# A change to a kernel

A Trainium2 kernel in raw Bass. Each change is traced through the code before it is run; then its result is given, and at the end why.

## The inputs

From the reference program:

~~~python
D_MODEL = 1024
BATCH = 1
SEQ = 512
DEPTH = 1
N_MIXERS = 2
RMS_EPS = 1e-6
DN_HEAD_DIM = 128
DN_HEADS = D_MODEL // DN_HEAD_DIM
DN_WIDTH = DN_HEADS * DN_HEAD_DIM
DN_CONV = 4
DN_CHUNK = 64
DN_IN = 4 * DN_WIDTH + 2 * DN_HEADS
SWA_HEAD_DIM = 64
SWA_HEADS = D_MODEL // SWA_HEAD_DIM
SWA_KV_HEADS = SWA_HEADS // 8
SWA_GROUP = SWA_HEADS // SWA_KV_HEADS
SWA_QKV = (SWA_HEADS + 2 * SWA_KV_HEADS) * SWA_HEAD_DIM
WINDOW = 128
SWA_BLOCK = WINDOW
NUM_BUCKETS = 32
MAX_DISTANCE = 128
D_FF = 4 * D_MODEL
N_DN_LAYERS = (DEPTH + N_MIXERS - 1) // N_MIXERS
N_SWA_LAYERS = DEPTH // N_MIXERS
NSA_HEADS = 8
NSA_KV_GROUPS = 2
NSA_HPG = NSA_HEADS // NSA_KV_GROUPS
NSA_HEAD_DIM = 64
NSA_WIDTH = NSA_HEADS * NSA_HEAD_DIM
NSA_KV_WIDTH = NSA_KV_GROUPS * NSA_HEAD_DIM
CMP_BLOCK = 32
CMP_STRIDE = 16
CMP_HIDDEN = 128
SLC_BLOCK = 64
SLC_TOPK = 16
WINDOW_2 = 512
N_BRANCH = 3
FORCED_SCORE = 1.0e4
MLA_HEADS = 8
MLA_NOPE_DIM = 64
MLA_ROPE_DIM = 32
MLA_V_DIM = 64
Q_BLOCK = 128
def setup_inputs(seed=0):
    out = dict(first_inputs(seed))
    for name, value in second_inputs(seed + 1).items():
        if name != "x":
            out[name + "_2"] = value
    return out
def setup_inputs(seed=0):
    import zlib
    import numpy as np
    out = dict(_drawn_inputs(seed))
    spreads = {}
    factors = {'norm_mix': 2.87,
     'norm_mlp': 3.322,
     'norm_final': 3.005,
     'dn_norm_w': 4.762,
     'ada_b_2': 8.0,
     'norm_g_2': 8.0,
     'cmp_pos_2': 8.0,
     'cmp_k_w1_2': 7.184,
     'cmp_k_w2_2': 6.742,
     'q_norm_g_2': 8.0,
     'w_q_up_2': 3.256,
     'kv_norm_g_2': 8.0,
     'final_norm_g_2': 2.818}
    for name, (base, spread) in spreads.items():
        noise = np.random.default_rng([zlib.crc32(name.encode()), seed]).standard_normal(out[name].shape)
        drawn = base * np.exp(spread * noise) if base else spread * noise
        out[name] = __import__('jax').numpy.asarray(drawn.astype(out[name].dtype))
    for name, factor in factors.items():
        out[name] = (out[name] * factor).astype(out[name].dtype)
    return out
~~~

## The kernel

This version passes the check below. Parts that the changes do not touch are left out, as marked.

~~~python
import itertools
from contextlib import ExitStack
import numpy as np
import concourse.bass as bass
from concourse import mybir
P = 128
D = 1024
T = 512
KT = D // P
CH = T // P
H = 8
FF = 4 * D
QUARTERS = FF // D
EPS = 1e-6
F_A = 4
BLK = 32
NBLK = P // BLK
# ... lines 18 to 26 left out
MN, MR = 64, 32
MD = MN + MR
CMP_BLOCK, CMP_STRIDE, CMP_HID = 32, 16, 128
# ... lines 30 to 40 left out
CMP_HALF = CMP_BLOCK // 2
# ... lines 42 to 44 left out
FILLS = ["q1", "kc", "vc", "q2", "q3", "cq0", "cq1", "ckv"] + [f"z{u}" for u in range(KT)]
UNITS2 = ["ks", "vs", "q0", "gk", "kw", "vw"] + FILLS + [f"o{part}{m}" for part in "AB" for m in range(KT)] + ["oC", "oD"]
N2 = {name: U_TWO + n for n, name in enumerate(UNITS2)}
BANK2 = {name: 6 if name == "q0" else n % 2 for name, n in N2.items()}
UNIT_KS = {"oA": KH, "oB": 2, "oC": KT, "oD": KT}
# ... lines 50 to 62 left out
HOOKS = unit_hooks()
assert len(HOOKS) == len(FILLS)
UNIT_READER = {name: (("dve", f"sum {name}") if name[0] == "o" else ("dve", name[0] + " " + name[1]) if name[0] == "z"
                      else ("act", f"ev {name}")) for name in UNITS2}
AUXU = ["ks", "vs", "q0", "gk", "kw", "vw", "q1", "q2", "q3"]
# ... lines 68 to 73 stand in the diff
        "rotate kc": ("dve", "kc sin"), "block scores 0": ("dve", "scaled 0"),
        "block scores 1": ("dve", "scaled 1"), "latent sums": ("dve", "latent base"), "block turned 0": ("act", "ev block 0"),
        "block turned 1": ("act", "ev block 1"), "latent root 0": ("dve", "cq 1"), "latent root 1": ("dve", "ckv"),
        "block values 0": ("dve", "block out 0"), "block values 1": ("dve", "block out 1"),
        "block values 2": ("dve", "block out 2"), "block values 3": ("dve", "block out 3")}
JOBS.update({"q rope 0": ("act", "ev q rope 0"),
             "q up 0": ("act", "ev q up 0"), "k up 0": ("act", "ev k up 0")})
JOBS.update({f"latent values {_c}": ("act", f"latent values {_c}") for _c in range(CH)})
JOBS.update({"q up 1": ("act", "ev q up 1"), "k up 1": ("act", "ev k up 1"),
             "q rope 1": ("act", "ev q rope 1"), "turned 4": ("dve", "mixed 4"),
             "q up 2": ("act", "ev q up 2"), "k up 2": ("act", "ev k up 2"), "turned 5": ("dve", "mixed 5"),
             "q up 3": ("act", "ev q up 3"), "k up 3": ("act", "ev k up 3"), "turned 6": ("dve", "mixed 6")})
ROPE_STEP, PAIR_STEP = (54, 71), (60, 67, 76, 84)
JOBS[f"turned {KT - 1} 0"] = ("dve", f"mixed {KT - 1} 0")
TWO_PI = 6.28125, 0.0019350051879882812, 3.0199159819567e-07
MAGIC = 1.5 * 2.0 ** 23
DN_ORDER = (["gates"] + [f"k{h}" for h in range(H)] + ["q0", "v0"] + [f"z{h}" for h in range(H)]
            + [f"{n}{h}" for h in range(1, H) for n in "qv"])
UNIT = {name: n for n, name in enumerate(DN_ORDER)}
CONVS = [name for name in DN_ORDER if name[0] in "qkv"]
CONV = {name: n for n, name in enumerate(CONVS)}
assert len(DN_ORDER) == DN_UNITS
def side_by_side(parts):
    cols, at, blocks = {}, 0, []
    for name, block in parts.items():
# ... lines 99 to 101 left out
    return np.ascontiguousarray(np.concatenate(blocks, axis=1).astype(np.float32)), cols
def shape_constants():
    i = np.arange(P)
    parts = {}
    parts["ident"] = np.eye(P)
    parts["mean"] = np.full((P, P), 1.0 / D)
    parts["ones"] = np.ones((P, P))
    parts["eps"] = np.tile(np.array([[EPS] * 4 + [EPS * EPS] * 4]), (P, 1))
    parts["upto"] = (i[:, None] <= i[None, :]) * 1.0
    parts["after"] = (i[:, None] > i[None, :]) * 1.0
    parts["negup"] = np.where(i[:, None] <= i[None, :], 0.0, NEG)
    return side_by_side(parts)
def shape_constants_2():
    i = np.arange(P)
    parts = {}
    parts["causal"] = np.where(i[None, :] <= i[:, None], 0.0, NEG)
    blk, t = np.arange(NCP)[None, None, :], (np.arange(CH) * P)[None, :, None] + i[:, None, None]
    seen = (blk * CMP_STRIDE + CMP_BLOCK - 1 <= t) & (blk < NC)
# ... lines 120 to 125 stand in the diff
        f = np.array([inv[p % half] * (-1.0 if p % width < half else 1.0) for p in range(P)])
        parts[name] = f[:, None]
    return side_by_side(parts)
VEC_ROWS = {"norm_mlp": KT, "norm_final": KT, "norm_g_2": KT,
            "ada_b_2": 3 * KT, "q_norm_g_2": 2, "kv_norm_g_2": 1, "dn_norm_w": 1, "c_2": KT}
# ... lines 131 to 134 left out
def build(nc, A, out, const_cols, const2_cols):
    F32, F32R = mybir.dt.float32, mybir.dt.float32r
    ALU, ACT, AX = mybir.AluOpType, mybir.ActivationFunctionType, mybir.AxisListType
    ctx = ExitStack()
    with ctx:
# ... lines 140 to 142 left out
        def sb(name, shape, dt=F32):
            o = place[0]
            place[0] += ((int(np.prod(shape[1:])) * 4 + 31) // 32) * 32
# ... lines 146 to 152 left out
        K = {n: const[:, a:b] for n, (a, b) in const_cols.items()}
        vec = sb("vec", [P, NVEC])
        mod = sb("mod", [P, 4 * KT])
# ... lines 156 to 213 left out
        mod_w = sb("mod_w", [P, 3 * D])
        mod_acc = sb("mod_acc", [P, 3 * D])
# ... lines 216 to 224 left out
        raw = sb("raw", [P, 3, T])
# ... lines 226 to 230 left out
        K2 = {n: const2[:, a:b] for n, (a, b) in const2_cols.items()}
        table = sb("table", [P, 4, T])
# ... lines 233 to 249 left out
        gated_at = place[0]
        gated = sb("gated", [P, 2, T])
        kz[1] = at("kz1", [P, 2, T], F32, gated_at)
        rcos = sb("rcos", [P, T])
# ... lines 254 to 259 stand in the diff
        turn = at("turn", [P, 4, T], F32, w1_at)
        ang = at("ang", [P, 2, T], F32, w1_at + 4 * T * 4)
        pos_i = at("pos_i", [P, T], I32, w1_at + 6 * T * 4)
        xb = at("xb", [P, CMP_HALF, 2, NCP], F32, mlp_end)
        hid4 = at("hid4", [P, 2, 4, NCP], F32, w1_at)
# ... lines 265 to 269 left out
        kcT, vcT = (at(n, [P, T], F32, kv_at + b * T * 4) for b, n in enumerate(("kcT", "vcT")))
        csc = at("csc", [P, 2, T], F32, kv_at)
        wkn, wkv = (at(n, [P, QH, MN], F32, kv_at + b * QH * MN * 4) for b, n in enumerate(("wkn", "wkv")))
        wqn = at("wqn", [P, 2, QH, MN], F32, raw_at)
        wqr = at("wqr", [P, 2, 2, 4, MR], F32, raw_at + 2 * QH * MN * 4)
        qraw = [at("qraw0", [P, T], F32, w1_at + (CMP_HALF * CMP_HID + 2 * T) * 4), zth]
# ... lines 276 to 301 left out
        ps = ctx.enter_context(nc.psum_tensor("ps", [P, 8, T], F32))
        gc_rows = nc.dram_tensor("gc_rows", (H * CH, P), F32, kind="Internal").ap()
        low_blocks = nc.dram_tensor("low_blocks", (H, CH, NBLK, BLK * BLK), F32, kind="Internal").ap()
        inv_blocks = nc.dram_tensor("inv_blocks", (H, CH, NBLK, BLK * BLK), F32, kind="Internal").ap()
# ... lines 306 to 323 left out
        swap_in = [sem(f"swap_in{b}") for b in range(2)]
        tiles = range(KT)
        STEPS = {
            "pe": ["mlp sums", "mlp across", "modulation", "positions turned", "square sums 2", "root 2 across",
                "turn vs", "turn gate", "turn vw", "square sums 1",
                "root 1 across", "hidden k", "hidden v", "second layer", "rotate kc",
                "block scores 0", "block scores 1", "latent sums", "block turned 0", "block turned 1",
                "latent root 0", "latent root 1", "block values 0", "block values 1", "block values 2",
                "block values 3", "q rope 0", "q up 0", "k up 0", "latent values 0", "latent values 1",
                "latent values 2", "latent values 3", "q up 1", "k up 1", "turned 0", "turned 1", "turned 2",
                "turned 3", "q rope 1", "turned 4", "q up 2", "k up 2", "turned 5", "q up 3", "k up 3",
                "turned 6", "oC0", "oC1", "oC2", "oC3", "oC4", "oC5", "turned 7 0", "oC6", "oC7", "oD0 0", "oD1 0",
                "turned 7 1", "oD2 0", "oD3 0", "back 0 0", "oD4 0", "oD5 0", "back 1 0", "oD6 0", "oD7 0",
                "back 2 0", "oD0 1", "oD1 1", "back 3 0", "oD2 1", "oD3 1", "back 0 1", "oD4 1", "oD5 1", "back 1 1",
                "oD6 1", "oD7 1", "back 2 1", "back 3 1"],
            "act": ["mlp root", "mlp high 0", "mlp high 1", "mlp high 2", "mlp high 3", "mlp high 4", "mlp high 5",
                "mlp high 6", "mlp high 7", "tables", "gain root", "root 2", "h high 0", "h high 1", "h whole 1",
                "h high 2", "h high 3", "h whole 3", "h high 4", "h high 5", "h whole 5", "h high 6", "h high 7",
                "h whole 7", "ev vs", "ev ks", "ev q0", "ev gk", "ev kw", "gate tanh", "ev vw", "ev root 1", "ev q1",
                "ev kc", "ev vc", "tanh k", "ev q2", "tanh v", "ev q3", "ev cq0", "ev cq1", "square cq0",
                "square cq1", "ev ckv", "block exp", "square ckv", "z tanh 0", "ev block 0", "ev block 1",
                "z tanh 1", "z tanh 2", "z tanh 3", "ev q rope 0", "z tanh 4", "z tanh 5", "ev q up 0", "ev k up 0",
                "latent values 0", "z tanh 6", "latent values 1", "latent values 2", "latent values 3", "ev q up 1",
                "z tanh 7", "ev k up 1", "mix high 0", "mix high 1", "ev q rope 1", "mix high 2", "mix high 3",
                "ev q up 2", "mix high 4", "ev k up 2", "ev q up 3", "mix high 5", "ev k up 3", "mix high 6",
                "mix high 7 0", "root table", "mix high 7 1", "squares 0 0", "squares 0 1", "squares 1 0",
                "squares 1 1", "squares 2 0", "squares 2 1", "squares 3 0", "squares 3 1", "out root 0",
                "squares 0 2", "squares 0 3", "y 0", "squares 1 2", "squares 1 3", "y 1", "squares 2 2",
# ... lines 352 to 358 stand in the diff
                "post kw", "post vw", "x base", "x normed 0", "x normed 1", "x normed 2", "sin q1", "post q1",
                "x normed 3", "x normed 4", "x normed 5", "x normed 6", "x normed 7", "window k", "hidden k",
                "window v", "hidden v", "hidden v 4", "sin q2", "post q2", "kc", "block values", "kc cos", "kc sin",
                "kc rotated", "sin q3", "post q3", "scaled 0", "scaled 1", "max", "less max", "sum", "seen",
                "sum inv", "coef", "probs", "latent base q", "latent base", "z 0", "cq 0", "cq 1", "ckv",
                "block out 0", "z 1", "block out 1", "block out 2", "block out 3", "z 2", "z 3", "z 4", "sin up 0",
                "q ready 0", "q ready 1", "q ready 2", "z 5", "z 6", "q ready 3", "z 7", "mixed 0", "mixed 1",
                "mixed 2", "mixed 3", "sin up 1", "sum oA0", "mixed 4", "sum oA1", "q ready 4", "sum oA2",
                "q ready 5", "q ready 6", "sum oA3", "sum oA4", "q ready 7", "mixed 5", "sum oA5", "sum oA6",
# ... lines 368 to 370 left out
                "sum oD3 0", "sum oD4 0", "raw 0 0", "sum oD5 0", "sum oD6 0", "raw 1 0", "sum oD7 0", "sum oD0 1",
                "raw 2 0", "sum oD1 1", "row sums 0", "sum oD2 1", "sum oD3 1", "out inv 0", "y last 0", "sum oD4 1",
                "raw 0 1", "sum oD5 1", "y last 1", "sum oD6 1", "raw 1 1", "sum oD7 1", "raw 2 1", "row sums 1",
                "out inv 1", "y last 2", "y last 3", "y 3"],
            "pool": ["mlp low 1", "mlp low 3", "mlp low 5", "mlp low 7", "zero", "norm low 1", "norm low 3",
                "norm low 5", "norm low 7", "cos ks", "cos q0", "cos kr", "cos kw", "inv 1", "window zero", "cos q1",
                "cos q2", "block zero", "cos q3", "latent power", "key rows", "cos up 0", "mix low 0", "mix low 1",
                "cos up 1", "mix low 2", "mix low 3", "mix low 4", "mix low 5", "mix low 6"],
        }
        assert all(len(set(v)) == len(v) for v in STEPS.values())
        def step_count(who, name):
            return STEPS[who].index(name) + 1
# ... lines 383 to 390 left out
            def done(ins, name):
                assert STEPS[who][count[0]] == name, (who, STEPS[who][count[0]], name)
                count[0] += 1
                ins.then_inc(s[who + "_steps"], 1)
            return done
        def after(eng, who, name):
            eng.wait_ge(s[who + "_steps"], step_count(who, name))
# ... lines 398 to 408 left out
        BA_N = BA_LEAD + 16
# ... lines 410 to 431 left out
        def swapped(name):
            return (rsin, rs1)[SWAP_BUF[name]]
        def swap_count(name):
            return 16 * sum(SWAP_DMAS[m] for m in SWAPS[:SWAPS.index(name) + 1] if SWAP_BUF[m] == SWAP_BUF[name])
        def rope_rows(h):
            first = (1 - h % 2) * MN + h % 4 // 2 * MR
# ... lines 438 to 461 left out
        def _(sp):
            for c in range(CH):
                sp.dma_start(xn[:, c, :], A["x"][0, c * P:(c + 1) * P, :]).then_inc(x_in[c], 16)
            def load(n, slot, src, cols=P, ks=KT):
                if not isinstance(n, int) or n >= RING:
                    sp.wait_ge(s["w_lo"], n - RING + 1)
                sp.dma_start(stage[:, slot, 0:ks, 0:cols], src).then_inc(w_in[slot], 16)
            load(0, 0, w_in_T[:, :, FN - BA_LEAD:FN + 16], BA_N)
            load(1, 1, w_in_T[:, :, D:D + P])
            for name, r in VEC_ROWS.items():
                src = A[name]
                if len(src.shape) == 2:
                    src = src.rearrange("a c -> (a c)")
                sp.dma_start(rows[VEC_AT[name]:VEC_AT[name] + r, 0, :],
                             src.rearrange("(r p) -> r p", p=P)).then_inc(s["vec_in"], 16)
# ... lines 477 to 503 left out
            def blocks_to_low(heads, sem_in):
                for b in range(NBLK):
                    dst = low[b * BLK:(b + 1) * BLK, heads, :].rearrange("p h (c i) -> p (h c) i", c=CH)
                    src = inv_blocks[heads, :, b, :].rearrange("h c (r j) -> r (h c) j", j=BLK)
                    sp.dma_start(dst[:, :, b * BLK:(b + 1) * BLK], src).then_inc(sem_in, 16)
# ... lines 509 to 515 left out
            for n in range(5, DN_UNITS + KT):
# ... lines 517 to 527 left out
                if n - 10 == H - 1:
                    sp.wait_ge(s["low_out"], 16 * NBLK * H)
# ... lines 530 to 532 left out
                if n == 23:
                    sp.wait_ge(s["inv_step"], 2 * (BLK - 1))
                    first = CH * NBLK
                    inv_rows, blocks_out = inv_blocks.rearrange("h c b e -> (h c b) e"), blocks[:, :, :].rearrange("p r j -> p (r j)")
                    sp.dma_start(inv_rows[0:first], blocks_out[0:first]).then_inc(s["inv_out"], 16)
                    sp.wait_ge(s["inv_out"], 16)
                    blocks_to_low(slice(0, 1), s["inv_in0"])
                    sp.dma_start(inv_rows[first:], blocks_out[first:]).then_inc(s["inv_out1"], 16)
# ... lines 541 to 544 left out
            def mod_rows(kk):
                sp.wait_ge(s["mod_done"], kk * 3 + 3)
# ... lines 547 to 575 left out
            for m in range(KT):
                down_load(QUARTERS - 1, m)
            first_col = {"kc": AT_KC, "vc": AT_VC, "vs": AT_VS, "vw": AT_VW, "cq0": AT_CQ, "cq1": AT_CQ + P,
                         "ckv": AT_CKV, "ks": AT_KS, "kw": AT_KW}
            def load_two(name):
# ... lines 581 to 583 left out
                if name[0] == "q":
                    for half in range(2):
                        c = int(name[1]) * DK + half * 4 * DK
                        sp.dma_start(stage[:, slot, :, half * DK:(half + 1) * DK], w_in2_T[:, :, c:c + DK]).then_inc(w_in[slot], 16)
                elif name == "gk":
                    sp.dma_start(stage[:, slot, :, 0:MN], w_in2_T[:, :, AT_GATE:AT_GATE + MN]).then_inc(w_in[slot], 16)
                    sp.dma_start(stage[:, slot, :, MN:MD], w_in2_T[:, :, AT_KR:AT_KR + MR]).then_inc(w_in[slot], 16)
                elif name in ("oC", "oD"):
                    sp.dma_start(stage[:, slot, :, :].rearrange("p m c -> p (m c)"), w_out2_T[:, KH + 2 + (name == "oD"), :])\
                        .then_inc(w_in[slot], 16)
                elif name[0] == "o":
                    k0, m = {"A": 0, "B": KH}[name[1]], int(name[2])
                    ks = UNIT_KS[name[:2]]
                    sp.dma_start(stage[:, slot, 0:ks, :], w_out2_T[:, k0:k0 + ks, m * P:(m + 1) * P]).then_inc(w_in[slot], 16)
                else:
                    if name[0] == "z":
                        u = int(name[1])
                        c = AT_Z + u * P if u < 4 else AT_ZM + (u - 4) * P
# ... lines 602 to 609 stand in the diff
                        sp.dma_start(w1[w][:, :, :], A[f"cmp_{name1}_w1_2"][0].rearrange("(a p) h -> p a h", p=P))\
                            .then_inc(w1_in[w], 16)
                if name == "z5":
                    after(sp, "dve", "post q3")
                    w_q = A["w_q_up_2"][0].rearrange("(k p) (h c) -> k p h c", p=P, c=MD)
                    for k in range(2):
                        for g, odd in itertools.product(range(2), range(2)):
                            sp.dma_start(wqr[:, k, g, 2 - 2 * odd:4 - 2 * odd], w_q[k, :, 4 * g + odd:4 * g + 4:2, MN:])                                .then_inc(s["wq_in"], 16)
                    for k in range(2):
                        sp.dma_start(wqn[:, k], w_q[k, :, :, 0:MN]).then_inc(s["wq_in"], 16)
                if name == "z6":
                    after(sp, "pe", "block turned 1")
                    for part, dst in enumerate((wkn, wkv)):
                        sp.dma_start(dst[:, :, :], A["w_kv_up_2"][0].rearrange("r (h c) -> r h c", c=P)[:, :, part * MN:(part + 1) * MN])\
                            .then_inc(s["wv_in"], 16)
                if name == "z7":
                    after(sp, "pool", "key rows")
                    after(sp, "dve", "post kr")
                    for h in range(4):
                        sp.dma_start(km[rope_rows(h), h], krT[MN:MD, :]).then_inc(s["kr_in"], 16)
            after(sp, "pe", f"q up {QH // 2 - 1}")
            sp.dma_start(grow[:, :], A["final_norm_g_2"].unsqueeze(0).broadcast_to([P, D])).then_inc(s["grow_in"], 16)
            for c in range(CH):
                after(sp, "dve" if c == 3 else "act", f"y {c}")
                after(sp, "dve", f"y last {c}")
# ... lines 635 to 637 left out
        def _(act):
            def split_hi(n, slot, cols=P, ks=KT):
# ... lines 640 to 642 left out
                act.activation(whi[:, slot, 0:ks, 0:cols], stage[:, slot, 0:ks, 0:cols], ACT.Copy).then_inc(s["w_hi"], 1)
# ... lines 644 to 647 left out
            def root_diagonal(c):
                act.wait_ge(s["x_inv"], c + 1)
                act.activation(diag[:, c, :], K["ident"], ACT.Copy, scale=rtok[:, 1, c:c + 1]).then_inc(s["x_dg"], 1)
# ... lines 651 to 666 left out
            def tap0(name):
# ... lines 668 to 671 left out
                act.activation(acc[:, i % 2], ps[:, bank_of_unit(name), :], ACT.Copy,
                               scale=convw[:, 9 + "qkv".index(name[0]), h:h + 1]).then_inc(s["conv0"], 1)
# ... lines 674 to 740 left out
            for half in range(2):
                act.activation(ps[:, 6 + half, :], blocks_in[:, half * T:(half + 1) * T], ACT.Copy).then_inc(s["lb_ps"], 1)
# ... lines 743 to 783 left out
            def parts(g):
                act.wait_ge(s["inv_in0" if g == 0 else "inv_in1"], 16 * NBLK)
# ... lines 786 to 890 left out
            up_units(QUARTERS - 1)
            def split_two(name):
                n = N2[name]
                ks, cols = UNIT_KS[name[:2]] if name[0] == "o" else KT, MD if name == "gk" else P
                act.wait_ge(w_in[n % RING], loads(n) * 16)
                act.wait_ge(s["w_used"], n - RING + 1)
                act.activation(whi[:, n % RING, 0:ks, 0:cols], stage[:, n % RING, 0:ks, 0:cols], ACT.Copy).then_inc(s["w_hi"], 1)
            def ahead_of(name):
                return UNITS2[UNITS2.index(name) + RING]
            after(act, "act", "gain root")
            for m in range(KT):
                if m < KT - RING:
                    next_hi(U_MLP + (QUARTERS - 1) * 16 + KT + m, (U_MLP + m) % RING)
                elif m < KT - 1:
                    split_two(UNITS2[m - RING])
                act.wait_ge(s["res"], QUARTERS * KT + m + 1)
# ... lines 907 to 910 left out
            split_two(UNITS2[KT - 1 - RING])
            after(act, "dve", "mean 2")
            done(act.activation(nroot[:, 0:CH], xbase[:, 0:CH], ACT.Sqrt, bias=K["eps"][:, 4:5]), "root 2")
            for k in range(KT):
                after(act, "dve", f"h {k}")
# ... lines 916 to 929 stand in the diff
                n = N2[name]
                act.wait_ge(s["w_used"], n + 1)
                src = ps[:, BANK2[name], :]
                if name in ("kc", "vc"):
                    dst = (kcT if name == "kc" else vcT)[:, :]
                elif name[0] == "c":
                    dst = cn[:, ("cq0", "cq1", "ckv").index(name)]
                else:
                    x = AUXU.index(name)
                    if x >= 3:
                        last = AUXU[x - 3]
                        if last[0] == "v":
                            after(act, "pe", f"turn {last}")
                        else:
                            if last == "gk":
                                after(act, "pe", "turn gate")
                                last = "kr"
                            exchanged(last)
                            after(act, "pool", f"cos {last}")
                    dst = raw[:, x % 3]
# ... lines 950 to 960 stand in the diff
                if name not in ("ks", "vs"):
                    taken(name)
                split_two(ahead_of(name))
                if name == "kw":
                    after(act, "dve", "post gate")
# ... lines 966 to 992 left out
            def turned(i):
# ... lines 994 to 1008 left out
            def jobs(i):
# ... lines 1010 to 1012 left out
                if i in (12, 16):
                    block_tanh((12, 16).index(i))
# ... lines 1015 to 1017 left out
                if i == 28:
                    after(act, "act", "ev cq1")
                    for w in range(2):
                        done(act.activation(csq[:, w], cn[:, w], ACT.Square), f"square cq{w}")
                if i == 32:
                    after(act, "act", "ev ckv")
                    done(act.activation(csq[:, 2], cn[:, 2], ACT.Square), "square ckv")
                if i in (37, 38):
                    g = i - 37
                    after(act, "pe", f"block turned {g}")
                    done(act.activation(cpT[:, g], aux_bank(f"block turned {g}"), ACT.Copy), f"ev block {g}")
                if 63 <= i < 67:
                    c = i - 63
                    after(act, "pe", f"latent values {c}")
                    if c == 2:
                        after(act, "pool", "cos up 0")
                        exchanged("up 0")
                    done(act.activation(v_mla[:, c, :], aux_bank(f"latent values {c}"), ACT.Copy), f"latent values {c}")
                if i in ROPE_STEP:
                    g = ROPE_STEP.index(i)
                    after(act, "pe", f"q rope {g}")
# ... lines 1039 to 1046 stand in the diff
                            name = f"{'qk'[what]} up {j}"
                            after(act, "pe", name)
                            if what and j < 2:
                                after(act, "pool", "key rows")
                            else:
                                act.wait_ge(s["at_s"], 32 * (j + 1) if j < 2 else N_NSA + 8 * (j - 1))
                            for r in range(2):
                                ins = act.activation(dst[group(r), 2 * j % 4 + r], aux_bank(name)[group(r)], ACT.Copy)
                            done(ins, f"ev {name}")
# ... lines 1056 to 1058 left out
                if i in (76, 84, 92):
                    mix_high(4 + (76, 84, 92).index(i))
            for i in range(N_STEPS + 2):
# ... lines 1062 to 1064 left out
                if i >= 2:
                    turned(i - 2)
# ... lines 1067 to 1100 left out
        def _(pool):
# ... lines 1102 to 1113 left out
            pool.memset(blocks[:, :, :].rearrange("p r j -> p (r j)")[:, 0:BLK * BLK:BLK + 1], 1.0).then_inc(s["zeroed"], 1)
# ... lines 1115 to 1184 left out
            def split_two(name):
                n = N2[name]
                ks, cols = UNIT_KS[name[:2]] if name[0] == "o" else KT, MD if name == "gk" else P
                pool.wait_ge(s["w_hi"], n)
                pool.tensor_tensor(wlo[:, n % RING, 0:ks, 0:cols], stage[:, n % RING, 0:ks, 0:cols],
                                   whi[:, n % RING, 0:ks, 0:cols], ALU.subtract).then_inc(s["w_lo"], 1)
# ... lines 1191 to 1209 left out
                done(pool.tensor_tensor(rcos[:, :], raw[:, AUXU.index("gk" if name == "kr" else name) % 3],
                                        table[:, 3 if name == "kr" else 1], ALU.mult), f"cos {name}")
# ... lines 1212 to 1261 left out
        def _(dve):
# ... lines 1263 to 1354 left out
            taps("q0")
# ... lines 1356 to 1386 left out
            def base_turned(g):
                if g < 2:
                    dve.wait_ge(s[f"inv_in{g}"], 16 * NBLK)
# ... lines 1390 to 1527 left out
            for m in range(KT):
# ... lines 1529 to 1537 left out
                if m == 4:
# ... lines 1539 to 1541 left out
                    for j in range(3):
                        dve.memset(mod_acc[:, j * D:(j + 1) * D], 0.0).then_inc(s["mod_done"], 1)
# ... lines 1544 to 1559 left out
            def modulate(kk, j):
# ... lines 1561 to 1563 left out
                dve.wait_ge(s["mod_done"], kk * 3 + j + 1)
                cut = slice(j * D, (j + 1) * D)
                dve.scalar_tensor_tensor(out=mod_acc[:, cut], in0=mod_w[:, cut], scalar=cact[:, bass.ds(kk, 1)],
                                         in1=mod_acc[:, cut], op0=ALU.mult, op1=ALU.add).then_inc(s["mod_done"], 1)
# ... lines 1568 to 1585 left out
            def tables(m):
# ... lines 1587 to 1599 left out
                if m == 4:
                    for mm in range(2):
                        ins = dve.scalar_tensor_tensor(out=table[:, 2 * mm:2 * mm + 2], in0=turn[:, 2 * mm:2 * mm + 2],
                                                       scalar=-TWO_PI[0], in1=bc_mid(ang[:, mm], 2), op0=ALU.mult, op1=ALU.add)
                    tab(ins)
                if m in (5, 6):
                    tab(dve.scalar_tensor_tensor(out=table[:, :, :], in0=turn[:, :, :], scalar=-TWO_PI[m - 4], in1=table[:, :, :],
                                                 op0=ALU.mult, op1=ALU.add))
                if m == 7:
                    tab(dve.tensor_scalar(table[:, 1::2, :], table[:, 1::2, :], np.pi / 2, None, ALU.add))
                    tab(dve.tensor_scalar(table[:, :, :], table[:, :, :], 3.1415925, -3.1415925, ALU.min, ALU.max))
# ... lines 1611 to 1618 left out
            with dve.Fori(1, QUARTERS - 1) as q:
                for m in range(KT):
                    squared(q, m)
                for m in range(KT):
                    down_add(q, m)
            for m in range(KT):
# ... lines 1625 to 1630 stand in the diff
                    dve.tensor_copy(hf1[:, :, :], nsq[:, :, :]).then_inc(s["e_add"], 1)
                elif m < KT - 1:
                    dve.wait_ge(s["e_add"], m)
                    dve.tensor_tensor(hf1[:, :, :], hf1[:, :, :], nsq[:, :, :], ALU.add).then_inc(s["e_add"], 1)
                if m == KT - 1:
                    after(dve, "pe", "modulation")
                    done(dve.scalar_tensor_tensor(out=mod[:, 0:3 * KT], in0=ps[:, 7, 0:3 * KT], scalar=0.5, in1=V["ada_b_2"],
                                                  op0=ALU.mult, op1=ALU.add), "mod")
                    after(dve, "dve", "mod")
                    done(dve.scalar_tensor_tensor(out=mod[:, 3 * KT:4 * KT], in0=mod[:, KT:2 * KT], scalar=1.0, in1=V["norm_g_2"],
                                                  op0=ALU.add, op1=ALU.mult), "mod gain 1")
                    after(dve, "dve", "mod gain 1")
                    done(dve.tensor_tensor(mod[:, 3 * KT:4 * KT], mod[:, 3 * KT:4 * KT], V["norm_final"], ALU.mult), "mod gain 2")
            def norm_low(k):
                after(dve, "act", f"h high {k}")
                done(dve.scalar_tensor_tensor(out=hlo[:, k], in0=relu[:, k % 2], scalar=mod[:, k:k + 1], in1=hhi[:, k],
                                              op0=ALU.add, op1=ALU.subtract), f"norm low {k}")
            after(dve, "pe", "square sums 2")
            done(dve.tensor_reduce(xbase[:, 0:CH], ps[:, 2, 0:2 * CH].rearrange("p (two c) -> p c two", two=2), AX.X, ALU.add), "mean 2")
# ... lines 1650 to 1652 left out
            after(dve, "dve", "mod gain 2")
# ... lines 1654 to 1664 left out
            def rotated(name, dst, last):
# ... lines 1666 to 1668 left out
                dve.wait_ge(swap_in[SWAP_BUF[name]], swap_count(name))
                after(dve, "act", "tables")
                part = swapped(name)
                done(dve.tensor_tensor(part[rows_, :], part[rows_, :], table[rows_, 2 if name == "kr" else 0], ALU.mult),
                     f"sin {name}")
# ... lines 1674 to 1803 left out
            def most(i):
# ... lines 1805 to 1810 left out
                dve.tensor_tensor(own, own, K2["causal"], ALU.add).then_inc(s["at_mask"], 1)
                dve.wait_ge(s["at_mask"], i + 1)
                dve.tensor_reduce(amax[:, c], ps[:, 2 + i % 2, 0:(qt + 1) * P], AX.X, ALU.max).then_inc(s["at_max"], 1)
# ... lines 1814 to 1847 left out
            def jobs(i):
# ... lines 1849 to 1893 left out
                if i - 2 in ROPE_STEP:
                    g = ROPE_STEP.index(i - 2)
                    dve.wait_ge(swap_in[SWAP_BUF[f"up {g}"]], swap_count(f"up {g}"))
# ... lines 1897 to 1999 left out
        def _(pe):
# ... lines 2001 to 2048 left out
            def some(stream, n):
                for _ in range(n):
                    next(stream, None)
            pe.wait_ge(s["ba_hi"], 1)
            pe.wait_ge(s["w_hi"], 1)
            first = ((0, BA_N, ps[0:BA_N, 0, :]), (1, P, ps[:, 1, :]))
# ... lines 2055 to 2110 left out
            stream = dn_unit("k1")
# ... lines 2112 to 2132 left out
            def out_heads(m):
                return unit_parts(U_OUT + m, (U_OUT + m) % RING, ahi[0], alo[0],
                                  ready=lambda k: pe.wait_ge(s["g_lo"], k + 1), bank=out_bank(m))
# ... lines 2136 to 2147 left out
            stream = fillers()
# ... lines 2149 to 2165 left out
            def level_32b(g):
                pe.wait_ge(s["l32_ev"], g + 1)
                pe.wait_ge(s["attn_ready"], g) if g else pe.wait_ge(s["inv_step"], 2 * (BLK - 1))
# ... lines 2169 to 2348 left out
            def up_units(q):
                first = 2 if isinstance(q, int) and q == 0 else 0
                if first:
                    pe.wait_ge(s["res"], KT)
                    together = [unit_parts(U_MLP + m, (U_MLP + m) % RING, hhi, hlo, bank=up_bank(0, m))
                                for m in range(first)]
                    for k in range(KT):
                        after(pe, "pool" if k % 2 else "dve", f"mlp low {k}")
                        for e in together:
                            some(e, 3)
                for m in range(first, KT):
                    if m < 2:
                        pe.wait_ge(s["res"], q * KT + KT - 1 + m)
                    elif not first or m > 2:
                        pe.wait_ge(s["mlp_relu"], q * KT + m - 1)
                    unit(U_MLP + q * 16 + m, (U_MLP + m) % RING, hhi, hlo, bank=up_bank(q, m))
            def down_unit(q, m):
                pe.wait_ge(s["mlp_relu"], q * KT + KT - 1 + m) if m < 2 else \
                    pe.wait_ge(s["res"], KT + q * KT + m - 1)
                unit(U_MLP + q * 16 + KT + m, (U_MLP + m) % RING, ahi[0], alo[0],
                     ready=(lambda k: pe.wait_ge(s["mlp_lo"], q * KT + k + 1)) if m == 0 else None)
            def down_parts(q, m):
                pe.wait_ge(s["mlp_relu"], q * KT + KT - 1 + m) if m < 2 else \
                    pe.wait_ge(s["res"], KT + q * KT + m - 1)
                return unit_parts(U_MLP + q * 16 + KT + m, (U_MLP + m) % RING, ahi[0], alo[0])
            up_units(0)
            for m in range(KT):
                down_unit(0, m)
            with pe.Fori(1, QUARTERS - 1) as q:
                up_units(q)
# ... lines 2379 to 2396 stand in the diff
            keep_busy(5, 2)
            pe.wait_ge(s["e_add"], KT - 1)
            for c in range(CH):
                pe.matmul(ps[:, 2, c:c + 1], hf1[:, 0, c * P:(c + 1) * P], K["mean"][:, 0:1], start=True, stop=True)
            keep_busy(5, 1)
            pe.wait_ge(s["e_sq"], 2 * KT - 1)
            for c in range(CH):
                mm = pe.matmul(ps[:, 2, CH + c:CH + c + 1], nsq[:, 0, c * P:(c + 1) * P], K["mean"][:, 0:1], start=True, stop=True)
# ... lines 2405 to 2409 left out
            def two(name, ready=None, ks=range(KT), width=P):
                n = N2[name]
                return unit_parts(n, n % RING, hhi, hlo, width, ready, ks, ps[0:width, BANK2[name], :])
            def square_sums_1():
                pe.wait_ge(s["e_sq"], 2 * KT)
                after(pe, "dve", "positions")
                for c in range(CH):
                    pe.matmul(ps[:, 4, c:c + 1], hf1[:, 1, c * P:(c + 1) * P], K["mean"][:, 0:1], start=True, stop=False)
                    mm = pe.matmul(ps[:, 4, c:c + 1], nsq[:, 1, c * P:(c + 1) * P], K["mean"][:, 0:1], start=False, stop=True)
# ... lines 2419 to 2534 left out
            first = [two("ks"), two("vs"), two("q0")]
# ... lines 2536 to 2549 left out
            stream = two("gk", width=MD)
# ... lines 2551 to 2555 left out
            stream = two("kw")
# ... lines 2557 to 2560 left out
            stream = two("vw")
# ... lines 2562 to 2567 left out
            def out_fillers():
                for m in tiles:
# ... lines 2570 to 2572 left out
                    yield from two(f"oA{m}", ks=range(KH),
                                   ready=(lambda k: after(pe, "pool", f"mix low {k}")) if m == 0 else None)
                for m in tiles:
                    after(pe, *UNIT_READER[UNITS2[UNITS2.index(f"oB{m}") - 2]])
                    yield from two(f"oB{m}", ks=range(KH, KH + 2),
                                   ready=(lambda k: after(pe, "pool", f"mix low {k}")) if m == 0 else None)
# ... lines 2579 to 2594 left out
            stream = itertools.chain(fillers(), out_fillers(), last_fillers())
# ... lines 2596 to 2654 left out
            def turned(i):
# ... lines 2656 to 2736 left out
def kernel(**inputs):
# ... lines 2738 to 2741 left out
    def give(name, a):
        arrays[name] = a
        A[name] = nc.dram_tensor(name, a.shape, mybir.dt.from_np(a.dtype), kind="ExternalInput").ap()
# ... lines 2745 to 2754 left out
~~~

## The check

Each version is built for the chip and then run in the instruction-level simulator with its race detector on. The run must end, and the outputs must be finite and agree with the reference within bounds. A version can fail by a data race, a semaphore race, a deadlock, NaN or inf, wrong values, a read of memory that it has not written, or a refusal by the build. The simulator fills memory that was never written with NaN and refuses most reads of bytes that still belong to an earlier tile. The race detector takes semaphore waits and drains, with what follows from them, as order. Queue order serves between TensorE's matmuls and transposes, except in the row-tile case below; on another engine it does not order a compute instruction's write after an earlier compute instruction's read, whatever the distance. It also counts as data races, when nothing orders them, two engines on one PSUM bank and 32-partition quadrant, reads included; two matmuls from different row tiles of one tiling mode into one bank and quadrant; and two Pool instructions in which different Q7 cores both read or both write the same 16 partitions, the cores being counted from each operand's start partition. A wait on an engine's compute instruction covers its earlier compute instructions. Most reads of SBUF or PSUM bytes last written under another tensor's name are refused, padding included.

## Change 1, to the kernel above

~~~diff
--- before.py
+++ after.py
@@ -68,6 +68,7 @@
 ROPE = ["ks", "q0", "kr", "kw", "q1", "q2", "q3"]
 SWAPS = ROPE + ["up 0", "up 1"]
 SWAP_DMAS = {name: 2 if name == "kr" else 8 if name[0] == "u" else 4 for name in SWAPS}
+SWAP_AFTER = {"ks": 6, "q0": 8, "kr": 9, "kw": 10, "q1": 12, "q2": 15, "q3": 16, "up 0": 25, "up 1": 29}
 SWAP_BUF = {name: n % 2 if n < len(ROPE) else 0 for n, name in enumerate(SWAPS)}
 JOBS = {"turn vs": ("dve", "post vs"), "turn gate": ("dve", "post gate"), "turn vw": ("dve", "post vw"), "root 1 across": ("act", "ev root 1"), "hidden k": ("dve", "hidden k"),
         "hidden v": ("dve", "hidden v"), "second layer": ("dve", "block values"),
@@ -120,6 +121,7 @@
     parts["cmp_neg"] = np.where(seen, 0.0, NEG).reshape(P, -1)
     parts["cmp_one"] = (seen * 1.0).reshape(P, -1)
     parts["halves"] = np.eye(P)[i ^ 32]
+    parts["fold"] = np.tile(np.eye(BLK), (NBLK, 1))
     for name, width in (("freq", 64), ("freq_m", 32)):
         half = width // 2
         inv = np.float32(10000.0) ** (-np.arange(half, dtype=np.float32) / np.float32(half))
@@ -254,6 +256,7 @@
         nroot, nrec = sb("nroot", [P, 8]), sb("nrec", [P, 8])
         nfw = sb("nfw", [P, KT])
         csm = sb("csm", [P, 4, 32])
+        mod_part = csm[:, :, :].rearrange("p a n -> p (a n)")[:, 0:3 * KT * NBLK]
         lbase, lpow, minus_half = sb("lbase", [P, 8]), sb("lpow", [P, 8]), sb("minus_half", [P, 8])
         xbase = sb("xbase", [P, 8])
         assert place[0] <= 229344
@@ -352,7 +355,7 @@
                 "squares 2 3", "squares 3 2", "squares 3 3", "out root 1", "y 2"],
             "dve": ["mlp mean", "mlp inv", "mlp h 0", "mlp h 1", "mlp low 0", "mlp h 2", "mlp h 3", "mlp low 2",
                 "mlp h 4", "mlp h 5", "mlp low 4", "mlp h 6", "mlp h 7", "mlp low 6", "gain squared", "table 0",
-                "table 1", "table 2", "table 3", "table 4", "table 5", "table 6", "table 7", "table 8", "mod",
+                "table 1", "table 2", "table 3", "table 4", "table 5", "table 6", "table 7", "table 8", "mod turned", "mod parts", "mod",
                 "mod gain 1", "mod gain 2", "mean 2", "inv 2", "h 0", "h 1", "norm low 0", "h 2", "h 3",
                 "norm low 2", "h 4", "h 5", "norm low 4", "h 6", "h 7", "norm low 6", "positions", "post vs",
                 "sin ks", "post ks", "sin q0", "post q0", "post gate", "sin kr", "post kr", "gates", "sin kw",
@@ -602,8 +605,24 @@
                     else:
                         c = first_col[name]
                     sp.dma_start(stage[:, slot, :, :], w_in2_T[:, :, c:c + P]).then_inc(w_in[slot], 16)
-            for name in UNITS2:
+            def exchange(name):
+                half = 32 if name in AUXU else MR // 2
+                first, last = (MN, MD) if name == "kr" else (0, P)
+                r = ROPE.index(name) if name in ROPE else None
+                src = qraw[int(name[3])] if r is None else raw[:, AUXU.index("gk" if name == "kr" else name) % 3]
+                after(sp, "act", f"ev {'gk' if name == 'kr' else name if r is not None else 'q rope ' + name[3]}")
+                if r is None:
+                    after(sp, "dve", ("post q3", "q ready 3")[int(name[3])])
+                elif r >= 2:
+                    after(sp, "dve", f"post {ROPE[r - 2]}")
+                for r in range(first, last, half):
+                    other = first + (r - first ^ half)
+                    sp.dma_start(swapped(name)[r:r + half, :], src[other:other + half, :]).then_inc(swap_in[SWAP_BUF[name]], 16)
+            for n, name in enumerate(UNITS2):
                 load_two(name)
+                for rope in SWAPS:
+                    if n == SWAP_AFTER[rope]:
+                        exchange(rope)
                 if name == "gk":
                     after(sp, "dve", "table 8")
                     for w, name1 in enumerate(("k", "v")):
@@ -916,14 +935,6 @@
                 done(act.activation(hhi[:, k], relu[:, k % 2], ACT.Identity, bias=mod[:, k:k + 1]), f"h high {k}")
                 if k % 2:
                     done(act.activation(relu[:, 1], relu[:, 1], ACT.Identity, bias=mod[:, k:k + 1]), f"h whole {k}")
-            def exchange(name, src, free):
-                half = 32 if name in AUXU else MR // 2
-                first, last = (MN, MD) if name == "kr" else (0, P)
-                if free:
-                    after(act, "dve", free)
-                for r in range(first, last, half):
-                    other = first + (r - first ^ half)
-                    act.dma_start(swapped(name)[r:r + half, :], src[other:other + half, :]).then_inc(swap_in[SWAP_BUF[name]], 16)
             def exchanged(name):
                 act.wait_ge(swap_in[SWAP_BUF[name]], swap_count(name))
             def taken(name):
@@ -950,11 +961,6 @@
                 if name == "gk":
                     src, dst = src[0:MD], dst[0:MD]
                 done(act.activation(dst, src, ACT.Copy), f"ev {name}")
-                rope = "kr" if name == "gk" else name
-                if rope in ROPE:
-                    r = ROPE.index(rope)
-                    after(act, "act", f"ev {name}")
-                    exchange(rope, dst, f"post {ROPE[r - 2]}" if r >= 2 else None)
             taken("vs")
             taken("ks")
             for name in UNITS2[0:6]:
@@ -1039,8 +1045,6 @@
                     if g:
                         after(act, "dve", "z 7")
                     done(act.activation(qraw[g][:, :], aux_bank(f"q rope {g}"), ACT.Copy), f"ev q rope {g}")
-                    after(act, "act", f"ev q rope {g}")
-                    exchange(f"up {g}", qraw[g], ("post q3", "q ready 3")[g])
                 for j in range(QH // 2):
                     for what, dst in enumerate((qm, km)):
                         if i == PAIR_STEP[j] + what:
@@ -1625,6 +1629,12 @@
                 squared(QUARTERS - 1, m)
             for m in range(KT):
                 down_add(QUARTERS - 1, m)
+                if m == 4:
+                    dve.wait_ge(s["mod_done"], 3 * (KT + 1))
+                    done(dve.transpose(mod_w[:, :], mod_acc[:, :]), "mod turned")
+                if m == 5:
+                    after(dve, "dve", "mod turned")
+                    done(dve.tensor_reduce(mod_part, mod_w[:, :].rearrange("p (b i) -> p b i", i=BLK), AX.X, ALU.add), "mod parts")
                 dve.wait_ge(s["e_sq"], 2 * m + 2)
                 if m == 0:
                     dve.wait_ge(s["mlp_lo"], QUARTERS * KT)
@@ -2379,18 +2389,18 @@
                 for m in range(KT):
                     down_unit(q, m)
             up_units(QUARTERS - 1)
-            def modulation(m):
-                return pe.matmul(ps[:, 7, m:m + 1], mod_acc[:, m * P:(m + 1) * P], K["ones"][:, 0:1], start=True, stop=True)
-            for m in range(KT - 3):
+            def modulation(b):
+                return pe.matmul(ps[b * BLK:(b + 1) * BLK, 7, 0:3 * KT], K2["fold"],
+                                 mod_part.rearrange("p (m b) -> p b m", b=NBLK)[:, b], start=True, stop=True)
+            for m in range(KT - 1):
                 down_unit(QUARTERS - 1, m)
-            pe.wait_ge(s["mod_done"], 3 * (KT + 1))
-            for m in range(KT - 3, KT):
-                stream = down_parts(QUARTERS - 1, m)
-                for e in range(KT):
-                    some(stream, 3)
-                    mm = modulation((m - KT + 3) * KT + e)
-                some(stream, 1)
+            stream = down_parts(QUARTERS - 1, KT - 1)
+            some(stream, 12)
+            after(pe, "dve", "mod parts")
+            for b in range(NBLK):
+                mm = modulation(b)
             done(mm, "modulation")
+            some(stream, 13)
             pe.wait_ge(s["cpos_in"], 16)
             done(pe.transpose(ps[:, 4, P:P + CMP_HALF], cpos[0:CMP_HALF, :], ident[0:CMP_HALF, 0:CMP_HALF]),
                  "positions turned")
~~~

### Trace

1. The diff in order.
 - `SWAP_AFTER`: for each rotary name, the unit index after which SP issues the exchange.
 - `fold`: a [128, 32] constant in `const2`.
 - `mod_part`: a 96-column view of `csm`.
 - DVE steps: "mod turned" and "mod parts" before "mod".
 - SP: `exchange`, with waits on ACT and DVE, DMAs into `rsin`/`rs1`, and `swap_in`.
 - ACT: `exchange` and its calls removed, for seven names and for "up 0" and "up 1".
 - DVE: at m == 4 a transpose of `mod_acc` into `mod_w`; at m == 5 a reduce into `mod_part`.
 - PE: 24 one-column matmuls into bank 7 become four, one per quadrant, inside the last down unit.

2. Modulation arithmetic. The transpose works on 32×32 blocks (the Trainium skill's VectorE page: independently transposed blocks). So `mod_w[32a+i, 32B+j] = mod_acc[32a+j, 32B+i]`. The reduce over the innermost 32 gives `mod_part[32a+i, B]`, the sum over j of `mod_acc[32a+j, 32B+i]`; 3072/32 = 96 columns = 3·8·4, within csm's 128. `fold[p, j]` is 1 where p%32 == j. Matmul b takes columns `4m+b`, so row 32b+i, column m receives the sum over all p of `mod_acc[p, 128m+32b+i]`. That is what the old matmul with `ones` gave. First case b=0, m=0: columns 0..31 to rows 0..31. Last: b=3, m=23: columns 3040..3071 to rows 96..127. The values agree.

3. Operand legality. The matmul has K = 128 from partition 0, M = 32, N = 24, output at partitions 0, 32, 64 and 96; the Trainium skill's TensorE page lists these as column tile positions. All operands are fp32. The moving operand steps 4 elements along the partition, which is a free-dimension step. Each `start=True` clears only its own quadrant's bits, and nothing accumulates afterwards. Row tile is the same for all four, so queue order serves. The DVE operands are all SBUF and fp32.

4. Order around the transpose. `dve.wait_ge(s["mod_done"], 3 * (KT + 1))` is 27 = 3 memsets + 24 accumulations, the value PE waited for before. It covers the writes of `mod_acc` and the DVE reads of `mod_w`; the DMA rows of `mod_w` were consumed by those reads. "mod parts" waits for "mod turned", so the read after write is covered. Could the wait precede an accumulation in DVE's program? The old PE wait stood after down units 0..4, so accumulations could not depend on unit 5, and the visible loop body holds none; `down_add` is not printed. The old program would have hung if they needed unit 5. An accumulation issued in `down_add(3, 5)` ahead of its own wait is not excluded by print, but nothing points to one.

5. Can other memory users meet `mod_w` or `csm` here? `mod_w` was free after count 27 and is now held until "mod parts". The first late loader is w1, which waits only for "table 8"; it could already run without any modulation wait before, so it cannot overlay `mod_w` safely in the passing code. `csm` is read by PE until "modulation"; DVE "mod" waits for that step. The later users of `csm` are not printed, but its role comes with the block scores, after "h" and everything behind "mod". `mod_part` is a view of `csm` itself, so the name is one.

6. Who writes `fold` before PE reads it? PE waits for "mod parts", a DVE step after "table 8". The table steps need `freq`, which sits in the same `const2`; their wait is in left-out lines, and through it PE is ordered after the load. Growth is 128 bytes per partition; the total cannot be formed from the print.

7. PE and DVE circular wait? PE issues down units 0..6, then 12 parts of unit 7, then waits for "mod parts". DVE reaches that after `down_add(3, 5)` and the e_sq wait for m=4. ACT at m=4 performs `split_two("ks")`, needing unit U_TWO−4, down unit 4, to be used; it is. Unit 7's leading wait is `res` through `down_add` 5, which DVE does before "mod parts". After the matmuls 13 parts remain; the old stream took 8·3+1 = 25 = 12+13. "mod" at m=7 then waits for "modulation", already behind. The DVE step order, mod turned, mod parts, mod, matches STEPS. Closed.

8. Ring size for the exchange. `split_two(UNITS2[m - RING])` starts at m = KT − RING and must give index 0, so RING = 4. Load n therefore waits for Pool's low split of n−4. Indices: ks 0, vs 1, q0 2, gk 3, kw 4, vw 5, q1 6, kc 7, vc 8, q2 9, q3 10, cq0 11, cq1 12, ckv 13, z0 14 to z7 21, oA0 22 to oA7 29.

9. Does SP block ACT early? ACT order: ev vs, ev ks, split 4, split 5, ev q0, split 6, ev gk, split 7, ev kw, split 8, ev vw, split 9. Exchange ks comes after load 6, which needs split 2: done. `ev gk` waits for swap ks, and needs only load 6, present. Exchange q0 comes after load 8, which needs split 4; ev vw waits for it, and split 4 is earlier. Exchange kr after load 9 needs split 5, ev gk and "post ks"; ev q1 waits for it. Exchange kw after load 10 needs split 6 and "post q0"; ev q2 waits for it. No cycle.

10. Middle trips. q1 after load 12 needs split 8, made after ev kw. q2 after load 15 needs split 11, made after ev kc, with "post kw". q3 after load 16 needs split 12, made after ev vc, with "post q1", before the z5 load waits for "post q3". Each DVE sin step follows in the same order in STEPS. Closed.

11. The last ones. Exchange "up 0" after load 25 needs split 21. By the ahead-by-four pattern that follows z tanh 3, which precedes "ev q rope 0"; DVE's "sin up 0" follows "z 4". SP also passes "block turned 1" and Pool "key rows"; "key rows" stands before "cos up 0" on Pool, which "q ready 0" needs anyway. Whether it depends on a DVE score step between cannot be seen. "up 1" after load 29 needs split 25, made after z tanh 7; that stands before "ev q rope 1", and "sin up 1" stands before "sum oA0". The numbers sit inside the limits.

12. Buffers and counts. Buffer 0 takes ks, kr, q1, q3, up 0, up 1, and each waits for the former's post step ("post q3", then "q ready 3" for the two ups). Buffer 1 takes q0, kw, q2 likewise. So one exchange at a time is in flight per semaphore. DMA counts: 4 for a whole name, 2 for kr (rows 64..95 by 16), 8 for up. `r - first ^ half` parses as `(r - first) ^ half`. The sources are the same slices as before; for kr it is raw slot 3%3 = 0.

13. Waits gone from ACT: "post kr", "post kw", "post q1", "post q3", "q ready 3" and its own evictions. The overwriting of `raw` still waits for `exchanged(last)` and Pool's cos, so the DMA reads are covered. `v_mla` at c == 2 keeps its waits for "cos up 0" and `exchanged("up 0")`. qraw1 waits for "z 7". The squares of cn wait explicitly. No printed ACT access rests on a lost wait.

14. Weighing. Nothing printed fails. The riskiest new access is PE's read of `mod_part` in `csm`, closed by `after(pe, "dve", "mod parts")`; next is SP's stall at exchange "up 0", closed by load 25 needing only the low split of z7. Left-out lines (Pool's "key rows", `down_add`, the space total) leave some doubt. The forecast is a pass.

Verdict before the run: it passes the check (chance of passing: 78 in 100).

### Result

The version passed the check. It also gave the right result on a Trainium2 chip.

## Why change 1 passed

A near version deadlocked:

~~~text
DeadlockException: Deadlock detected!
simulate(): machine quiescent with 42 timeline(s) still parked — deadlock:
  core 0 I-10600: parked on SemWait { wait: SyncWait { sync_type: semaphore, id: 214, ant_name: Some("act_steps"), wait_mode: sem_ge_imm, wait_value: Some(28), wait_reg: None }, receive_overhead_ns: 29 }
  core 0 I-106
~~~

From that version to this one:

~~~diff
--- before.py
+++ after.py
@@ -69,5 +69,5 @@
 SWAPS = ROPE + ["up 0", "up 1"]
 SWAP_DMAS = {name: 2 if name == "kr" else 8 if name[0] == "u" else 4 for name in SWAPS}
-SWAP_AFTER = {"ks": 14, "q0": 16, "kr": 17, "kw": 18, "q1": 19, "q2": 19, "q3": 19, "up 0": 28, "up 1": 34}
+SWAP_AFTER = {"ks": 6, "q0": 8, "kr": 9, "kw": 10, "q1": 12, "q2": 15, "q3": 16, "up 0": 25, "up 1": 29}
 SWAP_BUF = {name: n % 2 if n < len(ROPE) else 0 for n, name in enumerate(SWAPS)}
 JOBS = {"turn vs": ("dve", "post vs"), "turn gate": ("dve", "post gate"), "turn vw": ("dve", "post vw"), "root 1 across": ("act", "ev root 1"), "hidden k": ("dve", "hidden k"),
~~~

The place most easily broken is the new order on SP, which now shares one queue between weight loads and rotary exchanges. Load `n` waits for `w_lo` of `n - RING + 1`, as `load` prints it (the wait in `load_two` is left out), so it needs unit n−4 split, first by ACT into `whi` and then by Pool. ACT before "ev gk" has made splits 4, 5 and 6 only, so SP can get as far as load 10. `exchanged(last)` then stops ACT at "ev gk" until the "ks" exchange has landed. `"ks": 6` issues it after load 6, which needs only split 2, so it goes out.

The near version had `"ks": 14`. Load 14 needs split 10, which ACT makes after "ev q1", behind "ev gk". SP therefore stops at load 11, ACT waits for a DMA that SP has not issued, and nothing moves.

The message fits: counting the ACT list, value 28 of `act_steps` is "ev gk". The parked instruction is a waiter for it; its engine is not named. The deciding rule, in the code, is that an exchange ACT waits for must stand ahead of any load needing a split ACT makes after that wait. The modulation fold forms the same sums, with the additions in another order, and its new accesses are ordered by the waits on `mod_done`, "mod turned" and "mod parts", as the code shows.

The trace in hindsight. The forecast was right. Step 9 decided it: its list of splits 4, 5 and 6 ahead of "ev gk", against load 6 needing split 2, is the margin the near version lost. Steps 10 and 11 recount correctly: load 15 needs split 11, load 25 split 21, load 29 split 25. No number is false. Step 13's list of waits gone from ACT is incomplete: the removed `exchange` also waited for "post ks" (for kr) and "post q0" (for kw); SP now makes those waits too.

Step 5's "so it cannot overlay `mod_w` safely" rests on the left-out placement of "table 8" and of `w1_at`, and does not follow from the print. Step 4 on `down_add`, step 6 on the `const2` load and the space total, and step 11 on "key rows" also rest on left-out lines. The pass settles these doubts for this version in the simulator, and the chip run gave the right result.

To carry over. When DMAs move from the engine that waits for them to a queue that also carries ring loads, compute for each DMA which split the load ahead of it needs, and check that the waiting engine makes that split before its wait.
